# A change to a kernel

A Trainium2 kernel in Tile for eight cores. Each change is traced through the code before it is run; then its result is given, and at the end why.

## The inputs

From the reference program:

~~~python
D_MODEL = 1024
BATCH = 1
SEQ = 1024
DEPTH = 1
GRID_W = 64
N_META = 16
EPS = 1e-6
NA_HEADS = 8
NA_HEAD_DIM = 64
NA_WIDTH = NA_HEADS * NA_HEAD_DIM
NA_WIN_H = 8
NA_WIN_W = 16
HG_HEADS = 4
HG_DK = 128
HG_DV = 128
HG_KDIM = HG_HEADS * HG_DK
HG_VDIM = HG_HEADS * HG_DV
HG_CHUNK = 16
D_FF = 4 * D_MODEL
IN_SPLIT = (NA_WIDTH, NA_WIDTH, NA_WIDTH,
            HG_KDIM, HG_KDIM, HG_KDIM, HG_VDIM, HG_VDIM,
            D_MODEL, D_MODEL)
IN_COLS = sum(IN_SPLIT)
kernel_name = "hybrid_natten_hgrn2_griffin_block"
_drawn_inputs = setup_float32
def setup_float32(seed: int = 0) -> dict:
    key = jax.random.key(0)
    ks = jax.random.split(key, 14)
    f32 = jnp.float32
    nrm = lambda k, shape, s: jax.random.normal(k, shape, f32) * s
    return {
        "x": nrm(ks[0], (BATCH, SEQ, D_MODEL), 1.0),
        "meta_tokens": nrm(ks[1], (N_META, D_MODEL), 1.0),
        "w_in": nrm(ks[2], (DEPTH, D_MODEL, IN_COLS), D_MODEL ** -0.5),
        "w_na_out": nrm(ks[3], (DEPTH, NA_WIDTH, D_MODEL), NA_WIDTH ** -0.5),
        "w_hg_out": nrm(ks[4], (DEPTH, HG_VDIM, D_MODEL), HG_VDIM ** -0.5),
        "w_o": nrm(ks[5], (DEPTH, D_MODEL, D_MODEL), D_MODEL ** -0.5),
        "w_up": nrm(ks[6], (DEPTH, D_MODEL, D_FF), D_MODEL ** -0.5),
        "w_down": nrm(ks[7], (DEPTH, D_FF, D_MODEL), D_FF ** -0.5),
        "norm_mix": 1.0 + nrm(ks[8], (DEPTH, D_MODEL), 0.05),
        "norm_mlp": 1.0 + nrm(ks[9], (DEPTH, D_MODEL), 0.05),
        "norm_final": 1.0 + nrm(ks[10], (D_MODEL,), 0.05),
        "hg_norm": 1.0 + nrm(ks[11], (DEPTH, HG_VDIM), 0.05),
        "na_rpb": nrm(ks[12], (DEPTH, NA_HEADS, 2 * NA_WIN_H - 1, 2 * NA_WIN_W - 1), 0.1),
        "hg_lb_logits": nrm(ks[13], (2, DEPTH + 1, HG_KDIM), 0.5),
    }
def setup_float32(seed=0):
    import zlib
    import numpy as np
    out = dict(_drawn_inputs(seed))
    spreads = {}
    factors = {'hg_norm': 3.246, 'na_rpb': 8.0, 'hg_lb_logits': 3.418}
    for name, (base, spread) in spreads.items():
        noise = np.random.default_rng([zlib.crc32(name.encode()), seed]).standard_normal(out[name].shape)
        drawn = base * np.exp(spread * noise) if base else spread * noise
        out[name] = __import__('jax').numpy.asarray(drawn.astype(out[name].dtype))
    for name, factor in factors.items():
        out[name] = (out[name] * factor).astype(out[name].dtype)
    return out
def setup_inputs():
    return {k: jnp.asarray(v).astype(jnp.bfloat16) for k, v in setup_float32(0).items()}
~~~

## The kernel

This version passes the check below.

~~~python
import numpy as np
import ml_dtypes
import concourse.bass as bass
from concourse import mybir
from concourse.replica_groups import PhysicalAddress, get_dma_mask_from_physical, logical_to_physical_core_id
AF = mybir.ActivationFunctionType
OP = mybir.AluOpType
AX = mybir.AxisListType
BF = mybir.dt.bfloat16
F32 = mybir.dt.float32
U16 = mybir.dt.uint16
GROUPS = [list(range(8))]
EPS = 1e-6
NEG = -1e30
NSLAB = 11
KT_RANGE = [(0, 4), (0, 4), (0, 5), (1, 6), (2, 7), (3, 8), (4, 8), (4, 8)]
def input_shard_spec():
    return {}
def _tables():
    b = ml_dtypes.bfloat16
    eye = np.eye(128, dtype=np.float32)
    w = np.arange(64)[None, :, None]
    c = np.arange(64)[None, None, :]
    d = np.arange(31)[:, None, None]
    g = (w - c + 15 == d).astype(np.float32).reshape(31, 4096)
    jr = np.zeros((15, 17), np.float32)
    for j in range(15):
        jr[j, 1 + j] = 1
    small = np.zeros((2, 128, 78), np.float32)
    for a in range(2):
        for cc in range(64):
            st = min(max(cc - 8, 0), 48)
            for ww in range(64):
                if not (st <= ww < st + 16):
                    small[:, a * 64 + cc, ww] = NEG
        for j in range(10):
            if not (-4 <= (j - 4) - a <= 3):
                small[:, a * 64:(a + 1) * 64, 64 + j] = NEG
    p = np.arange(128)
    msk = np.zeros((2, 128, 6, 32), np.uint16)
    s = np.arange(128)[:, None] % 32
    t = np.arange(32)[None, :]
    for dr in range(2):
        small[dr, :, 74] = 1 - dr
        small[dr, :, 75] = (p // 32) % 2 == dr
        small[dr, :, 76] = (p // 64) % 2 == dr
        msk[dr, :, 0] = (s == t)
        for i, h in enumerate((1, 2, 4, 8, 16)):
            es, et = (s // h) % 2, (t // h) % 2
            msk[dr, :, 1 + i] = (s // (2 * h) == t // (2 * h)) & (es == dr) & (et == 1 - dr)
    return eye.astype(b), g.astype(b), jr.astype(b), small.astype(b), msk
def kernel(tc, ins, outs):
    nc = tc.nc
    out = outs[0]
    perm_np, g_np, jr_np, small_np, msk_np = _tables()
    permd = nc.inline_tensor(perm_np, name="c_perm")
    gd = nc.inline_tensor(g_np, name="c_g")
    jrd = nc.inline_tensor(jr_np, name="c_jr")
    smalld = nc.inline_tensor(small_np, name="c_small")
    mskd = nc.inline_tensor(msk_np, name="c_msk")
    pid = nc.partition_id()
    dirv = pid % 2
    hd = pid // 2
    x = ins["x"][0]
    w_in = ins["w_in"][0]
    wv = w_in.rearrange("(k p) f -> p k f", p=128)
    from contextlib import ExitStack
    with ExitStack() as es:
        es.enter_context(tc.manual_schedule())
        P1 = es.enter_context(tc.sbuf_pool(name="p1", bufs=1))
        slabs = es.enter_context(tc.sbuf_pool(name="slabs", bufs=NSLAB))
        ps = es.enter_context(tc.psum_pool(name="ps", bufs=2))
        PA = es.enter_context(tc.sbuf_pool(name="pa", bufs=1))
        early = ExitStack()
        P2 = early.enter_context(tc.sbuf_pool(name="p2", bufs=1))
        wk = early.enter_context(tc.sbuf_pool(name="wk", bufs=2))
        sm = P1
        def psum(shape, dt, tag, bufs):
            return ps.tile(shape, dt, tag=tag, name="ps_" + tag, bufs=bufs)
        def mm_t():
            return psum([128, 512], F32, "mm", 2)
        nhalf = P1.tile([128, 8], F32, name="nhalf")
        nc.gpsimd.memset(nhalf[:], -0.5)
        perm = P1.tile([128, 128], BF, name="perm")
        xo = P1.tile([128, 1024], BF, name="xo")
        nc.sync.dma_start(out=xo[:], in_=x[bass.ds(pid * 128, 128), :])
        wg = [None] * 5
        wgv = [wv[:, :, 3584 + 512 * j: 4096 + 512 * j] for j in range(5)]
        wg[0] = slabs.tile([128, 8, 512], BF, tag="slab", name="slab", bufs=NSLAB)
        nc.scalar.dma_start(out=wg[0][:, 0:2], in_=wgv[0][:, 0:2])
        aT = PA.tile([128, 8, 8, 128], BF, name="aT", tag="aT")
        aTd = aT[:].rearrange("p r k t -> p r (k t)")
        gather = ExitStack()
        cc = gather.enter_context(tc.collective(replica_groups=GROUPS, shared_outs=[aTd], sems=1))
        nc.sync.dma_start(out=perm[:], in_=permd[:, :])
        I_ = perm[:]
        dumm = P1.tile([128, 512], BF, name="dumm")
        nc.vector.memset(dumm[:], 0.0)
        warm = P1.tile([128, 1], F32, name="warm")
        nc.scalar.activation(warm[:], nhalf[:, 0:1], AF.Tanh)
        gl = P1.tile([18, 128], BF, name="gl")
        nc.scalar.dma_start(out=gl[0:8, :], in_=ins["norm_mix"][0].rearrange("(k p) -> k p", p=128))
        nc.scalar.dma_start(out=gl[8:16, :], in_=ins["norm_mlp"][0].rearrange("(k p) -> k p", p=128))
        nc.scalar.dma_start(
            out=gl[16:18, :], in_=ins["hg_lb_logits"][bass.ds(dirv, 1), :, bass.ds(hd * 128, 128)].rearrange("o l p -> (o l) p"))
        wp = mm_t()
        for i in range(8):
            nc.tensor.matmul(wp[:], lhsT=dumm[:, 0:128], rhs=dumm[:], start=True, stop=True)
        wz = P2.tile([128, 8, 128], BF, name="wz")
        wq = P2.tile([128, 8, 128], BF, name="wq")
        wvi = P2.tile([128, 8, 192], BF, name="wvi")
        wqk = P2.tile([128, 8, 128], BF, name="wqk")
        jr = P2.tile([15, 17], BF, name="jr")
        nc.sync.dma_start(out=jr[:], in_=jrd[:, :])
        G = P2.tile([31, 64, 64], BF, name="G", tag="G")
        rpb = P2.tile([15, 31], BF, name="rpb")
        nc.sync.dma_start(out=rpb[:], in_=ins["na_rpb"][0][bass.ds(pid, 1), :, :].rearrange("o p f -> p (o f)"))
        nc.sync.dma_start(out=G[:], in_=gd[:, :].rearrange("p (w c) -> p w c", c=64))
        nc.sync.dma_start(out=wg[0][:, 2:8], in_=wgv[0][:, 2:8])
        nc.sync.dma_start(out=wz[:], in_=wv[:, :, bass.ds(2048 + dirv * 512 + hd * 128, 128)])
        small = P1.tile([128, 78], BF, name="small")
        nc.sync.dma_start(out=small[:], in_=smalld[bass.ds(dirv, 1), :, :].rearrange("o p f -> p (o f)"))
        msk = P2.tile([128, 6, 32], U16, name="msk")
        nc.sync.dma_start(out=msk[:], in_=mskd[bass.ds(dirv, 1), :, :, :].rearrange("o p a b -> p (o a) b"))
        xm = P2.tile([16, 1024], BF, name="xm")
        nc.sync.dma_start(out=xm[:], in_=ins["meta_tokens"][:, :])
        def slab(src, shape):
            t = slabs.tile(shape, BF, tag="slab", name="slab", bufs=NSLAB)
            nc.sync.dma_start(out=t[:], in_=src)
            return t
        def wg_slab(j):
            wg[j] = slab(wgv[j], [128, 8, 512])
        D = P2.tile([128, 8, 32], BF, name="D")
        nc.gpsimd.memset(D[:], 0.0)
        VI = P2.tile([128, 8, 193], BF, name="VI")
        nc.gpsimd.memset(VI[:, :, 192:193], 1.0)
        VIm = P2.tile([16, 193], BF, name="VIm")
        nc.gpsimd.memset(VIm[:, 192:193], 1.0)
        glT = P1.tile([128, 18], F32, name="glT")
        gmix, gmlp, lg = glT[:, 0:8], glT[:, 8:16], glT[:, 16:18]
        aTo = P2.tile([128, 8, 128], BF, name="aTo")
        aTm = P2.tile([128, 8, 16], BF, name="aTm")
        def rstd_of(ms, n, parts, name):
            v = P1.tile([128, 4], F32, tag="ms", name="ms", bufs=4)
            r = P1.tile([128, 4], F32, tag="rs", name="rs", bufs=6)
            nc.gpsimd.tensor_scalar(out=v[:parts, :n], in0=ms, scalar1=EPS, scalar2=None, op0=OP.add)
            nc.gpsimd.tensor_tensor(out=r[:parts, :n], in0=v[:parts, :n], in1=nhalf[:parts, :n], op=OP.pow)
            return r
        def mean_sq(dst, src, parts, on_act):
            junk = wk.tile([128, 1024], BF, tag="junk%d" % on_act, name="junk", bufs=1)
            if on_act:
                nc.scalar.activation(junk[:parts, :], src, AF.Square, scale=1.0 / 32, accum_out=dst)
            else:
                nc.vector.scalar_tensor_tensor(out=junk[:parts, :], in0=src, scalar=1.0 / 1024, in1=src,
                                               op0=OP.mult, op1=OP.mult, accum_out=dst)
        ssqx = P2.tile([128, 9], F32, name="ssqx")
        def own_tokens():
            junk = wk.tile([128, 1024], BF, tag="junk1", name="junk", bufs=1)
            nc.scalar.activation(junk[:, 0:512], xo[:, 0:512], AF.Square, scale=1.0 / 32, accum_out=ssqx[:, 0:1])
            nc.vector.scalar_tensor_tensor(out=junk[:, 512:1024], in0=xo[:, 512:1024], scalar=1.0 / 1024, in1=xo[:, 512:1024],
                                           op0=OP.mult, op1=OP.mult, accum_out=ssqx[:, 1:2])
            v = P1.tile([128, 4], F32, tag="ms", name="ms", bufs=4)
            r = P1.tile([128, 4], F32, tag="rs", name="rs", bufs=6)
            nc.gpsimd.tensor_scalar(out=v[:, 0:1], in0=ssqx[:, 0:1], scalar1=ssqx[:, 1:2], scalar2=EPS, op0=OP.add, op1=OP.add)
            nc.gpsimd.tensor_tensor(out=r[:, 0:1], in0=v[:, 0:1], in1=nhalf[:, 0:1], op=OP.pow)
            tp0 = psum([128, 18], BF, "tp", 1)
            nc.tensor.transpose(tp0[:], gl[:], perm[:18, :18])
            nc.vector.tensor_copy(glT[:], tp0[:])
            bias_rows()
            xs = P2.tile([128, 1024], BF, name="xs")
            for hh in range(2):
                sl = slice(hh * 512, hh * 512 + 512)
                nc.vector.tensor_scalar(out=xs[:, sl], in0=xo[:, sl], scalar1=r[:, 0:1], scalar2=None, op0=OP.mult)
            tps = []
            for hh in range(2):
                tp = psum([128, 4, 128], BF, ("tp", "hg")[hh], 1)
                for k in range(4):
                    nc.tensor.transpose(tp[:, k, :], xs[:, (4 * hh + k) * 128:(4 * hh + k + 1) * 128], I_)
                tps.append(tp)
            nc.vector.tensor_tensor(out=aTo[:, 0:4, :], in0=tps[0][:], in1=gmix[:, 0:4].unsqueeze(2).to_broadcast([128, 4, 128]), op=OP.mult)
            for k in (6, 7):
                nc.scalar.activation(aTo[:, k, :], tps[1][:, k - 4, :], AF.Copy, scale=gmix[:, k:k + 1])
            nc.vector.tensor_tensor(out=aTo[:, 4:6, :], in0=tps[1][:, 0:2, :], in1=gmix[:, 4:6].unsqueeze(2).to_broadcast([128, 2, 128]), op=OP.mult)
        def x_meta_stat():
            mean_sq(ssqx[:16, 8:9], xm[:], 16, True)
            r = rstd_of(ssqx[:16, 8:9], 1, 16, "m")
            nc.vector.tensor_scalar(out=xm[:], in0=xm[:], scalar1=r[:16, 0:1], scalar2=None, op0=OP.mult)
        def gather_tokens():
            (recv,) = cc.sems
            inc = cc.remote_dma_broadcast_einops(aTd, aTo[:].rearrange("p k t -> p (k t)"), remote_sem=recv, repeat="R p f -> S p R f")
            nc.gpsimd.memset(wq[:, 0, 0:1], 0.0)
            x_meta_stat()
            cc.wait_inc(recv, inc, acquire=[aTd])
            gather.close()
        def x_meta():
            p = psum([128, 8, 16], BF, "tp", 1)
            for k in range(8):
                nc.tensor.transpose(p[:, k, :], xm[:, k * 128:(k + 1) * 128], perm[:16, :16])
            nc.vector.tensor_tensor(out=aTm[:], in0=p[:], in1=gmix.unsqueeze(2).to_broadcast([128, 8, 16]), op=OP.mult)
        a_c = P2.tile([128, 1], F32, name="a_c")
        na_c = P2.tile([128, 1], F32, name="na_c")
        oma = P2.tile([128, 1], F32, name="oma")
        dl = P2.tile([128, 1], F32, name="dl")
        def gate_consts():
            nc.vector.tensor_tensor(out=dl[:], in0=lg[:, 0:1], in1=lg[:, 1:2], op=OP.subtract)
            nc.scalar.activation(dl[:], dl[:], AF.Tanh, scale=0.5)
            nc.vector.tensor_scalar(out=a_c[:], in0=dl[:], scalar1=-0.25, scalar2=0.25, op0=OP.mult, op1=OP.add)
            nc.vector.tensor_scalar(out=na_c[:], in0=a_c[:], scalar1=-1.0, scalar2=None, op0=OP.mult)
            nc.vector.tensor_scalar(out=oma[:], in0=a_c[:], scalar1=-1.0, scalar2=1.0, op0=OP.mult, op1=OP.add)
        f = P2.tile([128, 1040], F32, name="f")
        K = P2.tile([128, 1040], BF, name="K")
        q2 = P2.tile([128, 1024], BF, name="q2")
        Q = P2.tile([128, 1024], BF, name="Q")
        qT = P2.tile([64, 1024], BF, name="qT")
        kT = P2.tile([64, 1040], BF, name="kT")
        def proj(p, w, g):
            for k in range(8):
                nc.tensor.matmul(p[:], lhsT=w[:, k, :], rhs=aT[:, 4 * g:4 * g + 4, k, :], start=(k == 0), stop=(k == 7))
        def zfk(p, c0, n):
            sl = slice(c0, c0 + n)
            th = wk.tile([128, 512], F32, tag="th", name="th", bufs=3)
            nc.scalar.activation(th[:, :n], p[:, :n], AF.Tanh, scale=0.5)
            nc.vector.tensor_scalar(out=f[:, sl], in0=th[:, :n], scalar1=a_c[:], scalar2=oma[:], op0=OP.mult, op1=OP.add)
            nc.gpsimd.tensor_scalar(out=K[:, sl], in0=th[:, :n], scalar1=na_c[:], scalar2=a_c[:], op0=OP.mult, op1=OP.add)
        def qfin(p, g):
            sl = slice(g * 512, g * 512 + 512)
            tq = wk.tile([128, 512], F32, tag="th", name="tq", bufs=3)
            nc.scalar.activation(tq[:], p[:], AF.Tanh, scale=0.5)
            nc.vector.scalar_tensor_tensor(out=q2[:, sl], in0=tq[:], scalar=1.0, in1=p[:], op0=OP.add, op1=OP.mult)
            nc.vector.tensor_tensor(out=Q[:, sl], in0=q2[:, sl], in1=f[:, sl], op=OP.mult)
        FQ = []
        def fill(us):
            while us > 0 and FQ:
                try:
                    us -= next(FQ[0])
                except StopIteration:
                    FQ.pop(0)
        def upto(n):
            while len(FQ) > n:
                fill(0.01)
        def zqk_meta():
            p = mm_t()
            for k in range(8):
                nc.tensor.matmul(p[:, 0:16], lhsT=wz[:, k, :], rhs=aTm[:, k, :], start=(k == 0), stop=(k == 7))
            for k in range(8):
                nc.tensor.matmul(p[:, 16:32], lhsT=wqk[:, k, :], rhs=aTm[:, k, :], start=(k == 0), stop=(k == 7))
            zfk(p, 1024, 16)
            nc.scalar.activation(kT[:, 1024:1040], p[64:128, 16:32], AF.Copy)
            yield 0.45
        def values(j):
            p = mm_t()
            for tt in range(2):
                for k in range(8):
                    nc.tensor.matmul(p[:, tt * 192:(tt + 1) * 192], lhsT=aT[:, 2 * j + tt, k, :],
                                     rhs=wvi[:, k, :], start=(k == 0), stop=(k == 7))
                    if tt * k < 7:
                        yield 0.1
            nc.scalar.activation(VI[:, 2 * j:2 * j + 2, 0:192], p[:, 0:384].rearrange("p (a b) -> p a b", a=2), AF.Copy)
            yield 0.1
        def values_meta():
            p = mm_t()
            for k in range(8):
                nc.tensor.matmul(p[:16, 0:192], lhsT=aTm[:, k, :], rhs=wvi[:, k, :], start=(k == 0), stop=(k == 7))
                if k < 7:
                    yield 0.1
            nc.scalar.activation(VIm[:, 0:192], p[:16, 0:192], AF.Copy)
            yield 0.1
        def qk(c0, n):
            p = mm_t()
            for k in range(8):
                nc.tensor.matmul(p[:, :n], lhsT=wqk[:, k, :],
                                 rhs=aT[:, c0 // 128:c0 // 128 + 4, k, :], start=(k == 0), stop=(k == 7))
                if k < 7:
                    yield n / 2000
            nc.scalar.activation(qT[:, c0:c0 + n], p[0:64, :n], AF.Copy, scale=0.125)
            nc.scalar.activation(kT[:, c0:c0 + n], p[64:128, :n], AF.Copy)
            yield n / 2000
        R = P2.tile([31, 17], BF, name="R")
        def bias_rows():
            p = psum([128, 512], F32, "hg", 1)
            nc.tensor.matmul(p[:31, 0:17], lhsT=rpb[:], rhs=jr[:], start=True, stop=True)
            nc.vector.tensor_copy(R[:], p[:31, 0:17])
        def bias_tables():
            tb = psum([128, 64, 16], F32, "S", 2)
            for w_ in range(64):
                for a in range(2):
                    nc.tensor.matmul(tb[64 * a:64 * a + 64, w_, :], lhsT=G[:, w_, :], rhs=R[:, 1 - a:17 - a], start=True, stop=True,
                                     skip_group_check=True)
                if w_ < 63:
                    yield 0.055
            nc.vector.tensor_tensor(out=T2[:], in0=tb[:].rearrange("p w m -> p m w"),
                                    in1=small[:, 0:64].unsqueeze(1).to_broadcast([128, 16, 64]), op=OP.add)
            nc.vector.tensor_tensor(out=T2i[:], in0=T2[:, 3:13, :], in1=small[:, 64:74].unsqueeze(2).to_broadcast([128, 10, 64]), op=OP.add)
            yield 0.02
        T2 = P2.tile([128, 16, 64], BF, name="T2")
        T2i = P2.tile([128, 10, 64], BF, name="T2i")
        fl = P2.tile([128, 3], F32, name="fl")
        src = dirv
        dst = dirv * (-1) + 1
        Fs = [f] + [P2.tile([128, 1024 >> (l + 1)], F32, name="F%d" % (l + 1)) for l in range(7)]
        tag = ("hg", "tp")
        def tree_ps(g, l, n):
            t = psum([128, 512], F32, tag[g], 1)[:, 0:4 * n] if l % 2 else psum([128, 1024], F32, "S", 2)[:, 0:4 * n]
            return t.rearrange("p (a b) -> p a b", a=4)
        def small_level(g, rhs, mi):
            pl = tree_ps(g, mi, 32)
            for c in range(4):
                for j in range(4):
                    o = g * 512 + c * 128 + 32 * j
                    nc.tensor.matmul(pl[32 * j:32 * j + 32, c, :], lhsT=K[:, o:o + 32], rhs=rhs[:, o:o + 32],
                                     start=True, stop=True, skip_group_check=True)
            return lambda: nc.vector.copy_predicated(D[:, 4 * g:4 * g + 4, :], msk[:, mi, :].unsqueeze(1).to_broadcast([128, 4, 32]), pl[:])
        def level(g, l):
            if l < 0:
                return small_level(g, q2, 0)()
            h = 1 << l
            n = 512 >> l
            cs = slice(4 * g, 4 * g + 4)
            post = None
            if h <= 16:
                post = small_level(g, Q, 1 + l)
            elif h == 32:
                for j in range(4):
                    nc.vector.tensor_copy(A[32 * j:32 * j + 32, cs, 32 * j:32 * j + 32], D[32 * j:32 * j + 32, cs, :])
                pl = tree_ps(g, 6, 32)
                for c in range(4):
                    for j in range(4):
                        o = g * 512 + c * 128
                        nc.tensor.matmul(pl[32 * j:32 * j + 32, c, :], lhsT=K[:, o + 32 * j:o + 32 * j + 32],
                                         rhs=Q[:, o + 32 * (j ^ 1):o + 32 * (j ^ 1) + 32], start=True, stop=True, skip_group_check=True)
                for j in range(4):
                    nc.scalar.activation(A[32 * j:32 * j + 32, cs, 32 * (j ^ 1):32 * (j ^ 1) + 32], pl[32 * j:32 * j + 32, :, :], AF.Copy,
                                         scale=fl[32 * j:32 * j + 32, 1:2])
            else:
                pl = tree_ps(g, 7, 64)
                for c in range(4):
                    for b in range(2):
                        o = g * 512 + c * 128
                        nc.tensor.matmul(pl[64 * b:64 * b + 64, c, :], lhsT=K[:, o + 64 * b:o + 64 * b + 64],
                                         rhs=Q[:, o + 64 * (1 - b):o + 64 * (1 - b) + 64], start=True, stop=True, skip_group_check=True)
                for b in range(2):
                    nc.scalar.activation(A[64 * b:64 * b + 64, cs, 64 * (1 - b):64 * (1 - b) + 64], pl[64 * b:64 * b + 64, :, :], AF.Copy,
                                         scale=fl[64 * b:64 * b + 64, 2:3])
            nb = 512 // (2 * h)
            sl = slice(g * 512, g * 512 + 512)
            qv = Q[:, sl].rearrange("p (b u h) -> p b u h", u=2, h=h)
            kv = K[:, sl].rearrange("p (b u h) -> p b u h", u=2, h=h)
            fv = Fs[l][:, g * n:g * n + n].rearrange("p (b u) -> p b u", u=2)
            def upd(eng, v, ui, fi):
                vu = v[:, :, bass.ds(ui, 1), :]
                eng.tensor_tensor(out=vu, in0=vu, in1=fv[:, :, bass.ds(fi, 1)].unsqueeze(3).to_broadcast([128, nb, 1, h]), op=OP.mult)
            upd(nc.gpsimd, kv, src, dst)
            upd(nc.vector, qv, dst, src)
            if post:
                post()
            nc.vector.tensor_tensor(out=Fs[l + 1][:, g * n // 2:g * n // 2 + n // 2], in0=fv[:, :, 0], in1=fv[:, :, 1], op=OP.mult)
        def meta_state():
            fm = P2.tile([128, 16], F32, name="fm")
            nc.gpsimd.tensor_copy(fm[:], f[:, 1024:1040])
            n = 16
            for l in range(4):
                h = 1 << l
                kv = K[:, 1024:1040].rearrange("p (b u h) -> p b u h", u=2, h=h)
                fv = fm[:, 0:n].rearrange("p (b u) -> p b u", u=2)
                nc.gpsimd.tensor_tensor(out=kv[:, :, 0, :], in0=kv[:, :, 0, :], in1=fv[:, :, 1:2].to_broadcast([128, n // 2, h]), op=OP.mult)
                if l < 3:
                    fn = P2.tile([128, n // 2], F32, name="fm%d" % l)
                    nc.gpsimd.tensor_tensor(out=fn[:], in0=fv[:, :, 0], in1=fv[:, :, 1], op=OP.mult)
                    fm = fn
                    n //= 2
        S = [P2.tile([128, 128], F32, name="S%d" % c, tag="Sst", bufs=3) for c in range(1)]
        KTm = P2.tile([16, 128], BF, name="KTm")
        def state0():
            tp = psum([128, 128], BF, "mm", 2)
            nc.tensor.transpose(tp[:16, :], K[:, 1024:1040], I_)
            nc.vector.tensor_copy(KTm[:], tp[:16, :])
            yield 0.1
        def state0b():
            p = mm_t()
            nc.tensor.matmul(p[:, 0:128], lhsT=KTm[:], rhs=VIm[:, 0:128], start=True, stop=True)
            nc.vector.tensor_scalar(out=S[0][:], in0=p[:, 0:128], scalar1=fl[:, 0:1], scalar2=None, op0=OP.mult)
            nc.scalar.activation(Sb[:, bass.ds(dirv * 7, 1), :], S[0][:].unsqueeze(1), AF.Copy)
            yield 0.1
        def kt(g):
            tp = psum([128, 4, 128], BF, "mm", 2)
            for c in range(4):
                nc.tensor.transpose(tp[:, c, :], K[:, g * 512 + c * 128:g * 512 + (c + 1) * 128], I_)
            nc.vector.tensor_copy(KT[:, 4 * g:4 * g + 4, :], tp[:])
            yield 0.3
        def states():
            pl = psum([128, 8, 128], F32, "S", 2)
            for c in range(8):
                nc.tensor.matmul(pl[:, c, :], lhsT=KT[:, c, :], rhs=VI[:, c, 0:128], start=True, stop=True, skip_group_check=True)
            for j in range(7):
                c = j + dirv * (7 - 2 * j)
                c1 = j + 1 + dirv * (5 - 2 * j)
                S.append(P2.tile([128, 128], F32, name="S%d" % (j + 1), tag="Sst", bufs=3))
                nc.vector.scalar_tensor_tensor(out=S[j + 1][:].unsqueeze(1), in0=S[j][:].unsqueeze(1), scalar=Fs[7][:, bass.ds(c, 1)],
                                               in1=pl[:, bass.ds(c, 1), :], op0=OP.mult, op1=OP.add)
                nc.scalar.activation(Sb[:, bass.ds(c1, 1), :], S[j + 1][:].unsqueeze(1), AF.Copy)
            yield 0.6
        shg = P1.tile([128, 8, 128], BF, name="shg")
        def scan_out(g):
            p = psum([128, 4, 128], F32, "mm", 2)
            for j in range(4):
                c = 4 * g + j
                nc.tensor.matmul(p[:, j, :], lhsT=A[:, c, :], rhs=VI[:, c, 0:128], start=True, stop=False, skip_group_check=True)
                nc.tensor.matmul(p[:, j, :], lhsT=Q[:, c * 128:(c + 1) * 128], rhs=Sb[:, c, :], start=False, stop=True, skip_group_check=True)
                if j < 3:
                    yield 0.14
            nc.vector.tensor_copy(shg[:, 4 * g:4 * g + 4, :], p[:])
            yield 0.14
        sna = P1.tile([128, 8, 64], BF, name="sna")
        at = {}
        def att_a(i):
            t0, t1 = KT_RANGE[i]
            nk = t1 - t0
            wkeys = nk * 128
            sp = psum([128, 1024], F32, "S", 2)
            qs = qT[:, i * 128:(i + 1) * 128]
            tbl = T2i if nk == 5 else T2
            m0 = 0 if nk == 5 else 2 * t0 - 2 * i + 7
            nc.tensor.matmul(sp[:, 0:512], lhsT=I_, rhs=tbl[:, m0:m0 + 8, :], start=True, stop=False, skip_group_check=True)
            nc.tensor.matmul(sp[:, 0:512], lhsT=qs, rhs=kT[:, t0 * 128:t0 * 128 + 512], start=False, stop=True, skip_group_check=True)
            if nk == 5:
                nc.tensor.matmul(sp[:, 512:640], lhsT=I_, rhs=tbl[:, 8:10, :], start=True, stop=False, skip_group_check=True)
                nc.tensor.matmul(sp[:, 512:640], lhsT=qs, rhs=kT[:, t0 * 128 + 512:t0 * 128 + 640], start=False, stop=True, skip_group_check=True)
            nc.tensor.matmul(sp[:, wkeys:wkeys + 16], lhsT=qs, rhs=kT[:, 1024:1040], start=(nk == 4), stop=True, skip_group_check=True)
            nmx = wk.tile([128, 1], F32, tag="nmx", name="nmx", bufs=3)
            nc.vector.tensor_reduce(out=nmx[:], in_=sp[:, 0:wkeys + 16], op=OP.max, axis=AX.X, negate=True)
            pe = wk.tile([128, 656], BF, tag="pe", name="pe", bufs=3)
            nc.scalar.activation(pe[:, 0:wkeys + 16], sp[:, 0:wkeys + 16], AF.Exp, bias=nmx[:])
            at[i] = pe
        def att_b(i):
            t0, t1 = KT_RANGE[i]
            nk = t1 - t0
            wkeys = nk * 128
            pe = at[i]
            bank = psum([128, 1024], BF, tag[i % 2], 1)
            tp = bank[:, 0:768].rearrange("p (a b) -> p a b", a=6)
            for j in range(nk):
                nc.tensor.transpose(tp[:, j, :], pe[:, j * 128:(j + 1) * 128], I_)
            nc.tensor.transpose(tp[:16, nk, :], pe[:, wkeys:wkeys + 16], I_)
            pT = wk.tile([128, 6, 128], BF, tag="pT", name="pT", bufs=2)
            nc.vector.tensor_copy(pT[:, 0:nk, :], tp[:, 0:nk, :])
            nc.scalar.activation(pT[:16, nk, :], tp[:16, nk, :], AF.Copy)
            at[i] = (pT, bank)
        def att_c(i):
            t0, t1 = KT_RANGE[i]
            nk = t1 - t0
            pT, bank = at[i]
            p = bank[:, 768:1024].bitcast(F32)
            for j in range(nk):
                nc.tensor.matmul(p[:, 0:65], lhsT=pT[:, j, :], rhs=VI[:, t0 + j, 128:193], start=(j == 0), stop=False, skip_group_check=True)
            nc.tensor.matmul(p[:, 0:65], lhsT=pT[:16, nk, :], rhs=VIm[:, 128:193], start=False, stop=True, skip_group_check=True)
            rc = wk.tile([128, 1], F32, tag="rc", name="rc", bufs=3)
            nc.vector.reciprocal(rc[:], p[:, 64:65])
            nc.vector.tensor_scalar(out=sna[:, i, :], in0=p[:, 0:64], scalar1=rc[:], scalar2=None, op0=OP.mult)
        Gg = P1.tile([128, 512], BF, name="Gg")
        g2 = P2.tile([128, 512], F32, name="g2")
        gt = P1.tile([128, 2048], BF, name="gt")
        def gate(j):
            p = mm_t()
            if j == 0:
                for k in range(8):
                    nc.tensor.matmul(p[:], lhsT=aTo[:, k, :], rhs=wg[j][:, k, :], start=(k == 0), stop=(k == 7))
                    if k < 7:
                        yield 0.26
                tg = wk.tile([128, 512], F32, tag="th", name="tg", bufs=3)
                nc.scalar.activation(tg[:], p[:], AF.Tanh, scale=0.5)
                nc.vector.scalar_tensor_tensor(out=g2[:], in0=tg[:], scalar=1.0, in1=p[:], op0=OP.add, op1=OP.mult)
            else:
                for q in range(4):
                    for k in range(8):
                        nc.tensor.matmul(p[:, q * 128:(q + 1) * 128], lhsT=wg[j][:, k, q * 128:(q + 1) * 128], rhs=aTo[:, k, :],
                                         start=(k == 0), stop=(k == 7))
                        if q * k < 21:
                            yield 0.066
                nc.scalar.activation(gt[:, (j - 1) * 512:j * 512], p[:], AF.Tanh, scale=0.5)
            yield 0.066
        rna = P1.tile([128, 8, 64], BF, name="rna")
        rhg = P1.tile([128, 8, 128], BF, name="rhg")
        def a2a(dst, src, behind=None):
            with tc.collective(replica_groups=GROUPS, shared_outs=[dst[:]], sems=1) as cc:
                (recv,) = cc.sems
                inc = cc.remote_dma_broadcast_einops(dst[:], src[:], remote_sem=recv, rearrange="R p S f -> S p R f")
                if behind is not None:
                    nc.gpsimd.memset(behind, 0.0)
                cc.wait_inc(recv, inc, acquire=[dst[:]])
        ons = []
        def recurrent():
            rv = rhg[:].rearrange("p (h d) f -> p d h f", d=2)
            po = wk.tile([128, 4, 128], F32, name="po", tag="po", bufs=1)
            nc.gpsimd.tensor_tensor(out=po[:], in0=rv[:, 0, :, :], in1=rv[:, 1, :, :], op=OP.add)
            return po
        def rec2(po):
            ogs = wk.tile([128, 4, 128], F32, name="ogs", tag="th", bufs=3)
            nc.scalar.activation(ogs[:], po[:], AF.Square)
            oG = wk.tile([128, 4, 128], F32, name="oG", tag="th", bufs=3)
            nc.vector.tensor_tensor(out=oG[:].rearrange("p h f -> p (h f)"), in0=po[:].rearrange("p h f -> p (h f)"), in1=Gg[:], op=OP.mult)
            return ogs, oG
        def rec3(ogs):
            ssq4 = P1.tile([128, 4], F32, name="ssq4")
            nc.vector.tensor_reduce(out=ssq4[:], in_=ogs[:], op=OP.add, axis=AX.X)
            v4 = P1.tile([128, 4], F32, name="v4")
            r4 = P1.tile([128, 4], F32, name="r4")
            nc.gpsimd.tensor_scalar(out=v4[:], in0=ssq4[:], scalar1=16.0 / 512, scalar2=16 * EPS, op0=OP.mult, op1=OP.add)
            nc.gpsimd.tensor_tensor(out=r4[:], in0=v4[:], in1=nhalf[:, 0:4], op=OP.pow)
            return r4
        def rec4(oG, r4):
            on = P2.tile([128, 4, 128], BF, name="on")
            nc.vector.tensor_tensor(out=on[:], in0=oG[:], in1=r4[:, 0:4].unsqueeze(2).to_broadcast([128, 4, 128]), op=OP.mult)
            ons.append(on)
        def recurrent2():
            on = ons[0]
            ohT = P2.tile([128, 4, 128], BF, name="ohT")
            tp = psum([128, 4, 128], BF, "mm", 2)
            for k in range(4):
                nc.tensor.transpose(tp[:, k, :], on[:, k, :], I_)
            nc.vector.tensor_copy(ohT[:], tp[:])
            return ohT
        def recurrent3(ohT):
            for hh in range(2):
                sl = slice(hh * 512, hh * 512 + 512)
                yh = mm_t()
                for q in range(4):
                    for k in range(4):
                        nc.tensor.matmul(yh[:, q * 128:(q + 1) * 128], lhsT=whg[:, k, (4 * hh + q) * 128:(4 * hh + q + 1) * 128],
                                         rhs=ohT[:, k, :], start=(k == 0), stop=(k == 3))
                        if q * k < 9:
                            yield 0.066
                nc.vector.scalar_tensor_tensor(out=m2[:, sl], in0=gt[:, 1024 + hh * 512:1536 + hh * 512], scalar=1.0, in1=yh[:],
                                               op0=OP.add, op1=OP.mult)
                yield 0.066
        m2 = P1.tile([128, 1024], F32, name="m2")
        xoT = P1.tile([128, 1024], BF, name="xoT")
        xTg = P1.tile([128, 1024], F32, name="xTg")
        gmh = P1.tile([128, 8], F32, name="gmh")
        def x_own_T():
            tp = psum([128, 8, 128], BF, "mm", 2)
            for k in range(8):
                nc.tensor.transpose(tp[:, k, :], xo[:, k * 128:(k + 1) * 128], I_)
                if k < 7:
                    yield 0.066
            nc.vector.tensor_copy(xoT[:], tp[:].rearrange("p a b -> p (a b)"))
            nc.gpsimd.tensor_tensor(out=xTg[:].rearrange("p (a b) -> p a b", a=8), in0=xoT[:].rearrange("p (a b) -> p a b", a=8),
                                    in1=gmlp.unsqueeze(2).to_broadcast([128, 8, 128]), op=OP.mult)
            nc.gpsimd.tensor_scalar(out=gmh[:], in0=gmlp, scalar1=0.5, scalar2=None, op0=OP.mult)
            yield 0.066
        def send_hg():
            w2n = w2[:, 1]
            a2a(rhg, shg, w2n[:, 0, 0:1])
            nc.sync.dma_start(out=w2n, in_=wuv[:, :, 2048:2560])
            wup.append(w2n)
            wup.extend(slab(wuv[:, :, 512 * j:512 * j + 512], [128, 8, 512]) for j in (5, 6))
            nc.gpsimd.tensor_tensor(out=Gg[:], in0=g2[:], in1=hgn[:], op=OP.mult)
            yield 0.01
        if True:
            FQ.append(bias_tables())
            own_tokens()
            gather_tokens()
            nc.gpsimd.tensor_copy(fl[:], small[:, 74:77])
            gate_consts()
        nc.sync.dma_start(out=wq[:], in_=wv[:, :, bass.ds(1536 + hd * 128, 128)])
        nc.sync.dma_start(out=wqk[:, :, 0:64], in_=wv[:, :, bass.ds(pid * 64, 64)])
        nc.sync.dma_start(out=wqk[:, :, 64:128], in_=wv[:, :, bass.ds(512 + pid * 64, 64)])
        nc.sync.dma_start(out=wvi[:, :, 0:128], in_=wv[:, :, bass.ds(3072 + hd * 128, 128)])
        nc.sync.dma_start(out=wvi[:, :, 128:192], in_=wv[:, :, bass.ds(1024 + pid * 64, 64)])
        hgn = P1.tile([128, 512], BF, name="hgn")
        nc.sync.dma_start(out=hgn[:], in_=ins["hg_norm"][0:1, :].to_broadcast([128, 512]))
        gfin = P1.tile([128, 1024], BF, name="gfin")
        nc.sync.dma_start(out=gfin[:], in_=ins["norm_final"][:].unsqueeze(0).to_broadcast([128, 1024]))
        wg_slab(3)
        wg_slab(4)
        whg = slab(ins["w_hg_out"][0].rearrange("(k p) f -> p k f", p=128), [128, 4, 1024])
        wg_slab(1)
        wg_slab(2)
        wna = slab(ins["w_na_out"][0].rearrange("(k p) f -> p k f", p=128), [128, 4, 1024])
        wov = ins["w_o"][0].rearrange("(k p) f -> p k f", p=128)
        wo = [slab(wov[:, 4 * j:4 * j + 4, :], [128, 4, 1024]) for j in range(2)]
        wuv = ins["w_up"][0].rearrange("(k p) f -> p k f", p=128)
        wup = [slab(wuv[:, :, 512 * j:512 * j + 512], [128, 8, 512]) for j in range(3)]
        upto(0)
        AKS = P2.tile([128, 3, 8, 128], BF, name="AKS", tag="G")
        A, KT, Sb = AKS[:, 0], AKS[:, 1], AKS[:, 2]
        FQ += [gate(0)]
        upto(0)
        x_meta()
        FQ += [x_own_T()]
        upto(0)
        pz = mm_t()
        proj(pz, wz, 0)
        zfk(pz, 0, 512)
        pq = mm_t()
        proj(pq, wq, 0)
        qfin(pq, 0)
        pz = mm_t()
        proj(pz, wz, 1)
        zfk(pz, 512, 512)
        level(0, -1)
        level(0, 0)
        pq = mm_t()
        proj(pq, wq, 1)
        level(0, 1)
        qfin(pq, 1)
        FQ += [qk(0, 512), qk(512, 512), zqk_meta(), values(0), values(1), values_meta(), values(2), state0(), values(3), state0b()]
        fill(0.8 if i < 5 else 0.6)
        level(0, 2)
        fill(0.5)
        level(1, -1)
        level(0, 3)
        fill(0.5)
        level(1, 0)
        for l in range(4, 7):
            fill(0.5)
            level(0, l)
            fill(0.5)
            level(1, l - 3)
        for l in range(4, 7):
            fill(0.9)
            level(1, l)
        meta_state()
        fill(0.9)
        upto(7)
        FQ += [kt(0), kt(1), states(), gate(3), scan_out(0), scan_out(1), send_hg(), gate(4), gate(1), gate(2)]
        rec = {}
        for i in range(10):
            if i < 8:
                att_a(i)
            if i == 8:
                FQ.append(recurrent3(recurrent2()))
            fill(0.8 if i < 5 else 0.6)
            if i == 5:
                rec["po"] = recurrent()
            if i == 6:
                rec["r4"] = rec3(rec["s"][0])
            if 0 < i < 9:
                att_b(i - 1)
                fill(0.8 if i < 5 else 0.6)
            if i == 5:
                rec["s"] = rec2(rec["po"])
            if i == 7:
                rec4(rec["s"][1], rec["r4"])
            if i > 1:
                if i == 2:
                    upto(11)
                    w2 = PA.tile([128, 2, 8, 512], BF, name="w2", tag="aT")
                    wup.append(w2[:, 0])
                    nc.sync.dma_start(out=w2[:, 0], in_=wuv[:, :, 1536:2048])
                att_c(i - 2)
        t = slabs.tile([128, 8, 512], BF, tag="slab", name="slab", bufs=NSLAB)
        a2a(rna, sna, t[:, 0, 0:1])
        nc.sync.dma_start(out=t[:], in_=wuv[:, :, 3584:4096])
        wup.append(t)
        fill(100)
        wp = mm_t()
        def dummies(n):
            for _ in range(n):
                nc.tensor.matmul(wp[:], lhsT=dumm[:, 0:128], rhs=dumm[:], start=True, stop=True)
        dummies(2)
        early.close()
        P3 = es.enter_context(tc.sbuf_pool(name="p3", bufs=1, reuse_waits="tile"))
        wk = P3
        wdv = ins["w_down"][0].rearrange("(k p) f -> p k f", p=128)
        wdn = []
        for j in range(3):
            t = P3.tile([128, 4, 1024], BF, name="wdn%d" % j)
            nc.sync.dma_start(out=t[:], in_=wdv[:, 4 * j:4 * j + 4, :])
            wdn.append(t)
        wdn += [slab(wdv[:, 4 * j:4 * j + 4, :], [128, 4, 1024]) for j in range(3, 8)]
        onT = P3.tile([128, 4, 128], BF, name="onT")
        pv = psum([128, 4, 128], BF, "tp", 1)
        for k in range(4):
            nc.tensor.transpose(pv[:, k, :], rna[:, 2 * k:2 * k + 2, :].rearrange("p a b -> p (a b)"), I_)
        nc.scalar.activation(onT[:], pv[:], AF.Copy)
        dummies(2)
        mixT = P3.tile([128, 1024], BF, name="mixT")
        for hh in range(2):
            yn = psum([128, 512], F32, ("tp", "hg")[hh], 1)
            for q in range(4):
                for k in range(4):
                    nc.tensor.matmul(yn[:, q * 128:(q + 1) * 128], lhsT=wna[:, k, (4 * hh + q) * 128:(4 * hh + q + 1) * 128],
                                     rhs=onT[:, k, :], start=(k == 0), stop=(k == 3))
            sls = [slice(hh * 512 + v * 256, hh * 512 + v * 256 + 256) for v in range(2)]
            m1s = [P3.tile([128, 256], F32, name="m1", tag="m1", bufs=4) for v in range(2)]
            for v in range(2):
                nc.vector.scalar_tensor_tensor(out=m1s[v][:], in0=gt[:, sls[v]], scalar=1.0, in1=yn[:, v * 256:v * 256 + 256], op0=OP.add, op1=OP.mult)
            nc.vector.tensor_tensor(out=mixT[:, sls[0]], in0=m1s[0][:], in1=m2[:, sls[0]], op=OP.add)
            nc.gpsimd.tensor_tensor(out=mixT[:, sls[1]], in0=m1s[1][:], in1=m2[:, sls[1]], op=OP.add)
        hps = [psum([128, 2, 4, 128], F32, "S", 2) for _ in range(2)]
        hp = [hps[c // 4][:, (c % 4) // 2, c % 2, :] for c in range(8)]
        mT = P3.tile([128, 8, 128], BF, name="mT")
        for kk in range(2):
            for c in range(8):
                for k in range(4 * kk, 4 * kk + 4):
                    nc.tensor.matmul(hp[c], lhsT=wo[kk][:, k % 4, c * 128:(c + 1) * 128], rhs=mixT[:, k * 128:(k + 1) * 128],
                                     start=(k == 0 and c % 2 == 0), stop=(k == 7), skip_group_check=True)
                if kk == 1 and c % 4 == 3:
                    for d in range(c - 3, c + 1):
                        nc.vector.scalar_tensor_tensor(out=mT[:, d, :], in0=hp[d], scalar=gmh[:, d:d + 1], in1=xTg[:, d * 128:(d + 1) * 128],
                                                       op0=OP.mult, op1=OP.add)
        h = P3.tile([128, 1024], BF, name="h")
        hT = P3.tile([128, 1024], BF, name="hT")
        u2 = P3.tile([128, 32, 128], BF, name="u2")
        hs = P3.tile([128, 1], F32, name="hs")
        r2 = P3.tile([128, 1], F32, name="r2")
        for j in range(8):
            p = mm_t()
            for k0 in ((0, 4) if j == 0 else (0,)):
                for q in range(4):
                    for k in range(k0, k0 + 4 if j == 0 else 8):
                        nc.tensor.matmul(p[:, q * 128:(q + 1) * 128], lhsT=wup[j][:, k, q * 128:(q + 1) * 128], rhs=mT[:, k, :],
                                         start=(k == 0 and (j > 0 or q == 0)), stop=(k == 7), skip_group_check=(j == 0))
            r = P3.tile([128, 512], F32, tag="relu", name="relu", bufs=2)
            nc.scalar.activation(r[:], p[:], AF.Relu)
            nc.vector.tensor_tensor(out=u2[:, 4 * j:4 * j + 4, :].rearrange("p a b -> p (a b)"), in0=r[:], in1=r[:], op=OP.mult)
            if j == 0:
                for b in range(4):
                    sl = slice(b * 256, b * 256 + 256)
                    nc.vector.scalar_tensor_tensor(out=hT[:, sl], in0=hps[b // 2][:, b % 2, 0:2, :].rearrange("p a b -> p (a b)"), scalar=0.5,
                                                   in1=xoT[:, sl], op0=OP.mult, op1=OP.add)
            if j == 2:
                tp = psum([128, 1024], BF, "tp", 1)
                for c in range(8):
                    nc.tensor.transpose(tp[:, c * 128:(c + 1) * 128], hT[:, c * 128:(c + 1) * 128], I_)
                junk = P3.tile([128, 1024], BF, tag="junk", name="junk", bufs=1)
                nc.scalar.activation(h[:], tp[:], AF.Copy)
                nc.scalar.activation(junk[:], h[:], AF.Square, scale=1.0 / 32, accum_out=hs[:])
        nc.vector.tensor_scalar(out=r2[:], in0=hs[:], scalar1=EPS, scalar2=None, op0=OP.add)
        nc.vector.reciprocal(r2[:], r2[:])
        every = P3.tile([128, 8, 1024], BF, name="every")
        rfs = P3.tile([128, 8], F32, name="rfs")
        nc.gpsimd.memset(every[:], 0.0)
        nc.gpsimd.memset(rfs[:], 0.0)
        hg = P3.tile([128, 1024], BF, name="hg")
        h2 = m2
        fs = P3.tile([128, 4], F32, name="fs")
        fv = P3.tile([128, 1], F32, name="fv")
        rf = P3.tile([128, 1], F32, name="rf")
        dps = [psum([128, 512], F32, "tp", 1), psum([128, 512], F32, "S", 2), psum([128, 512], F32, "S", 2)]
        pieces = [(0, 512), (512, 384), (896, 128)]
        with tc.collective(replica_groups=GROUPS, shared_outs=[every[:], rfs[:]], sems=5) as cc:
            def to_first(dst, src, sem, sent, most=16, late=()):
                for arm in tc.SwitchCoreId([mybir.EngineType.Pool]):
                    rank = arm.logical % 8
                    here = arm.logical - rank
                    def phys(r):
                        return logical_to_physical_core_id(here + r, node_id_4=arm.node_id_4, trn_type="TRN2")
                    def lanes(r):
                        m = get_dma_mask_from_physical(phys(r), phys(0))
                        kept = [b for b in range(16) if m >> b & 1][:most]
                        return sum(1 << b for b in kept)
                    if rank:
                        pa = PhysicalAddress.from_phys(phys(0), node_id=arm.node_id_4)
                        cc.remote_dma(dst(rank), src, remote_sem=sem, dma_engine_mask=lanes(rank), pid=pa.pnc, routing_id=pa.rid,
                                      local_sem=sent)
                        counts[arm].append(lanes(rank).bit_count())
                        if late:
                            cc.wait_inc(sent, sum(counts[arm]), acquire_for_writing=late, block_collective=True)
                    else:
                        cc.wait_entry_barrier(synchronizes=[dst(r) for r in range(1, 8)])
                        cc.wait_inc(sem, sum(lanes(r).bit_count() for r in range(1, 8)), acquire=[dst(r) for r in range(1, 8)])
            counts = [[] for _ in range(512)]
            for i, (c0, n) in enumerate(pieces):
                sl = slice(c0, c0 + n)
                dp = dps[i][:, 0:n]
                for j in range(8):
                    for q in range(4):
                        nc.tensor.matmul(dp, lhsT=u2[:, 4 * j + q, :], rhs=wdn[j][:, q, sl],
                                         start=(j == 0 and q == 0), stop=(j == 7 and q == 3))
                nc.vector.scalar_tensor_tensor(out=h2[:, sl], in0=dp, scalar=r2[:], in1=h[:, sl], op0=OP.mult, op1=OP.add)
                junk = P3.tile([128, 512], BF, tag="junk2", name="junk2", bufs=1)
                nc.scalar.activation(junk[:, 0:n], h2[:, sl], AF.Square, scale=1.0 / 32, accum_out=fs[:, i:i + 1])
                nc.vector.tensor_tensor(out=hg[:, sl], in0=h2[:, sl], in1=gfin[:, sl], op=OP.mult)
                if i == 1:
                    nc.vector.scalar_tensor_tensor(out=fs[:, 3:4], in0=fs[:, 0:1], scalar=EPS, in1=fs[:, 1:2], op0=OP.add, op1=OP.add)
                to_first(lambda r, sl=sl: every[:, r, sl], hg[:, sl], cc.sems[i], cc.sems[4])
            nc.vector.tensor_tensor(out=fv[:], in0=fs[:, 2:3], in1=fs[:, 3:4], op=OP.add)
            nc.gpsimd.tensor_tensor(out=rf[:], in0=fv[:], in1=nhalf[:, 0:1], op=OP.pow)
            to_first(lambda r: rfs[:, r:r + 1], rf[:], cc.sems[3], cc.sems[4], most=4, late=[hg[:], rf[:]])
        outv = out[0].rearrange("(r p) f -> p r f", p=128)
        fo = P3.tile([128, 1024], BF, name="fo")
        nc.vector.tensor_scalar(out=fo[:], in0=hg[:], scalar1=rf[:], scalar2=None, op0=OP.mult)
        nc.sync.dma_start(out=outv[:, 0], in_=fo[:])
        for r in range(1, 8):
            if r % 3 == 2:
                nc.scalar.activation(every[:, r], every[:, r], AF.Copy, scale=rfs[:, r:r + 1])
            else:
                nc.vector.tensor_scalar(out=every[:, r], in0=every[:, r], scalar1=rfs[:, r:r + 1], scalar2=None, op0=OP.mult)
            nc.sync.dma_start(out=outv[:, r], in_=every[:, r])
~~~

## The check

Each version is built for the chip and then run in the instruction-level simulator with its race detector on. The run must end, and the outputs must be finite and agree with the reference within bounds. A version can fail by a data race, a semaphore race, a deadlock, NaN or inf, wrong values, a read of memory that it has not written, or a refusal by the build. The simulator fills memory that was never written with NaN and refuses most reads of bytes that still belong to an earlier tile. Tile gives a tile its slot at its first write; tiles of one tag take their slots in the order in which the code first writes them, while other ready work may be reordered; a deadlock over slots is found when the kernel is built.

## Change 1, to the kernel above

~~~diff
--- before.py
+++ after.py
@@ -229,12 +229,20 @@
             nc.vector.scalar_tensor_tensor(out=q2[:, sl], in0=tq[:], scalar=1.0, in1=p[:], op0=OP.add, op1=OP.mult)
             nc.vector.tensor_tensor(out=Q[:, sl], in0=q2[:, sl], in1=f[:, sl], op=OP.mult)
         FQ = []
+        GQ = []
+        owed = [0.0]
         def fill(us):
-            while us > 0 and FQ:
+            while us > 0 and (FQ or GQ):
+                q = FQ if FQ and (owed[0] <= 0 or not GQ) else GQ
                 try:
-                    us -= next(FQ[0])
+                    c = next(q[0])
+                    us -= c
+                    if q is GQ:
+                        owed[0] -= c
                 except StopIteration:
-                    FQ.pop(0)
+                    q.pop(0)
+                    if q is FQ:
+                        owed[0] = 0.33
         def upto(n):
             while len(FQ) > n:
                 fill(0.01)
@@ -611,6 +619,7 @@
         level(0, 3)
         fill(0.5)
         level(1, 0)
+        GQ += [gate(3), gate(4), gate(1), gate(2)]
         for l in range(4, 7):
             fill(0.5)
             level(0, l)
@@ -622,28 +631,30 @@
         meta_state()
         fill(0.9)
         upto(7)
-        FQ += [kt(0), kt(1), states(), gate(3), scan_out(0), scan_out(1), send_hg(), gate(4), gate(1), gate(2)]
+        FQ += [kt(0), kt(1), states(), scan_out(0), scan_out(1), send_hg()]
         rec = {}
         for i in range(10):
             if i < 8:
                 att_a(i)
-            if i == 8:
+            if i == 9:
                 FQ.append(recurrent3(recurrent2()))
             fill(0.8 if i < 5 else 0.6)
-            if i == 5:
+            if i == 6:
                 rec["po"] = recurrent()
-            if i == 6:
+            if i == 7:
                 rec["r4"] = rec3(rec["s"][0])
             if 0 < i < 9:
                 att_b(i - 1)
                 fill(0.8 if i < 5 else 0.6)
-            if i == 5:
+            if i == 4:
+                upto(0)
+            if i == 6:
                 rec["s"] = rec2(rec["po"])
-            if i == 7:
+            if i == 8:
                 rec4(rec["s"][1], rec["r4"])
             if i > 1:
                 if i == 2:
-                    upto(11)
+                    upto(7)
                     w2 = PA.tile([128, 2, 8, 512], BF, name="w2", tag="aT")
                     wup.append(w2[:, 0])
                     nc.sync.dma_start(out=w2[:, 0], in_=wuv[:, :, 1536:2048])
~~~

### Trace

1. The hunks in order.
   - `fill` gains a second queue `GQ` and a debt `owed`. Both queues emit generators that use PSUM tag `mm` (2 slots).
   - `GQ += [gate(3), gate(4), gate(1), gate(2)]` is placed after `level(1, 0)`. It touches `wg[j]`, `aTo` and `gt`.
   - The later `FQ +=` loses its four gates and keeps `kt`, `states`, `scan_out`, `send_hg`.
   - `recurrent3(recurrent2())` moves from i=8 to 9, `recurrent` 5→6, `rec3` 6→7, `rec2` 5→6, `rec4` 7→8.
   - `upto(0)` is added at i=4, and `upto(11)` becomes `upto(7)`.

2. Queue logic. If FQ is non-empty, `owed[0] > 0` and GQ is non-empty, GQ is chosen. If GQ is empty, FQ is chosen. If FQ is empty, GQ is chosen. The loop condition `(FQ or GQ)` excludes both being empty, so `q[0]` always exists. Each GQ yield lowers `owed`, so `upto` cannot spin for ever: either the debt is paid or GQ drains. `FQ +=` and `GQ +=` extend in place in the scope that owns the lists, so `q is FQ` stays true. This closes.

3. Cost of a gate with j>0. The yields with `q * k < 21` number 8, 8, 8 and 7, plus the final one: 32 steps of 0.066, or 2.11. A debt of 0.33 buys 5 or 6 steps, so one gate stays open across several FQ units. The PSUM question follows from this.

4. Can the two `mm` slots run short? A middle trip: gate(3) holds one slot with its first quarter written, and `values(0)` takes the other. `values(0)` ends with its ACT copy into `VI`. Five gate matmuls follow, then `values(1)` writes a third `mm` tile.
   - Live at that point are gate(3) and the finished `values(0)`. The release of `values(0)` needs only the ACT copy already emitted, which needs only earlier matmuls.
   - If the slot just released is handed out, the PE waits for the ACT copy and proceeds. If slots were handed out in strict rotation, `values(1)` would need gate(3)'s slot while gate(3)'s remaining matmuls stand behind it on the PE, and that would be a cycle.
   - Tile takes a slot at first write from a pool of free slots, so the freed slot serves and no cycle forms.
   - The allocator's code under `manual_schedule` is not printed, so this remains the chief risk.

5. Is there ever a third open `mm` tile? During the tree levels after `qfin(pq, 1)` the inline code uses `hg`, `tp` and `S` only. `att_a` uses `S`; `att_b` and `att_c` use `tp`/`hg`. `states` uses `S`. The only inline `mm` user after GQ starts is `recurrent2()` at i=9. FQ was emptied at i=4, so at most one gate is open there. Its tile is evacuated by `tensor_copy(ohT...)` before `recurrent3` takes another. The bound of two open tiles holds.

6. Do interleaved accumulation groups clear each other's bits? The Trainium skill (PSUM) says that a starting matmul clears the bits of its whole bank over the quadrants written. Gate quarters share a bank, but each quarter finishes its 8 matmuls before the next starts, and clearing leaves the data alone. The FQ unit interleaved with it sits in the other `mm` slot, or in `S`, hence another bank. No group is damaged.

7. Does `recurrent3` read `gt[:, 1024:2048]` before gates 3 and 4 write it? The single queue used to force that order. Now the budget decides, so it has to be counted.
   - After `upto(0)` at i=4 FQ is empty, so the fills at i=5, 6, 7 and 8 go to GQ alone: two of 0.6 each, 4.8 in all. Gates 3 and 4 need 4.22.
   - Before that, up to sixteen FQ completions each bought about 0.33. Even fourteen give 4.6, so about 9.4 is available against 8.45 for all four gates.
   - Both needed gates, and very probably all four, are emitted before i=9. Their ACT writes precede the read, and dependency tracking orders them. Gates 1 and 2 are read only after `fill(100)`. This closes.

8. Does `zqk_meta` still precede `meta_state`? `meta_state` rescales the K columns that `zqk_meta` writes. Ahead of it in FQ stand qk(0) and qk(1), about 2.05 each. GQ can take 0.33 at once, for the debt left from `x_own_T`, and again after each unit that finishes once GQ is filled, so `zqk_meta` begins by roughly 5.2. The fills before `meta_state` are 0.6 (`i` is 7 there from the warm-up loop), 0.5, 0.5, then 3.0 and 2.7: 7.3. It precedes. `state0` must come after: `values(0)`, `values(1)`, `values_meta` and `values(2)` stand before it, and the extra GQ share only delays it. Both orders hold.

9. `upto(7)` at i=2. At most seven old units remain (`values(0)` to `state0b`), and six are added: 13. Reaching 7 leaves `state0b` and the six. The old 17 down to 11 left `state0b` and ten. The same work is therefore finished: all `values` and `values_meta`. The `aT` slot may then pass to `w2`, and `att_c(0)` finds its `VI` and `VIm`.

10. Could `send_hg` run before `w2` exists? The FQ budget after `zqk_meta` up to that point is about 3.65 + 4.0, less the GQ debts. From `values(0)` through `scan_out(1)` the cost is about 9.7 (7.4, then 0.6, 0.6 and 1.1). So `send_hg` comes after i=2, and before the end of `upto(0)` at i=4. `wup` keeps its order: index 3 from i=2, 4 to 6 from `send_hg`, 7 from the last slab.

11. The recurrent chain. `rec["po"]` is set at i=6 before `rec2` at i=6; `rec["s"]` is read by `rec3` at i=7 and `rec4` at i=8; `ons[0]` is appended at i=8 and read at i=9. `rhg` is received inside `send_hg`, now certainly emitted by i=4. The collective order (gather, `rhg`, `rna`, final) is the same on every core.

12. Slab slots and queues. `wup` 5 and 6 need released weight slabs. If gate(4) is emitted after those DMAs, only the sync queue waits, and gate(4)'s weights were queued earlier on it. The PE waits on nothing behind them. The last slab's memset on Pool may wait for `recurrent3`, whose PE and DVE work needs no later Pool instruction. No cycle closes.

13. `S` slots. `states` takes one while an `att_a` tile may hold the other; that one is released by its max and exp, already emitted. During `upto(0)` at i=4 the banks of att_b(2) and att_b(3) stay in `tp` and `hg`, which no remaining FQ unit uses. This closes.

14. Weighing. No certain fault emerged. The riskiest new access is the gate's `mm` tile held across several FQ units. It is closed by two open tiles at most and by allocation from free slots; a rotating allocator would turn it into a build deadlock. The next risk, `gt` read in `recurrent3`, is closed by the 4.8 of fill at i=5 to 8. The forecast is a pass, with deadlock as the main alternative.

Verdict before the run: it passes the check (chance of passing: 71 in 100).

### Result

The version passed the check.

## Why change 1 passed

A near version read memory that it had not written, or went out of bounds:

~~~text
concourse.bass_interp.WorkerFailure: Worker process crashed during simulation: 1 (exit code 1), 2 (exit code 1), 3 (exit code 1), 4 (exit code 1), 5 (exit code 1), 6 (exit code 1), 7 (exit code 1), 8 (exit code 1)
Worker 1 raised RuntimeError: Attempt to read data for sbuf tensor rhg_207 (id: 60) accessed memory that's uninitialized
(The other workers' errors are in this exception's `raised`, and on stderr.)
~~~

From that version to this one:

~~~diff
--- before.py
+++ after.py
@@ -637,17 +637,19 @@
             if i < 8:
                 att_a(i)
-            if i == 8:
+            if i == 9:
                 FQ.append(recurrent3(recurrent2()))
             fill(0.8 if i < 5 else 0.6)
-            if i == 5:
+            if i == 6:
                 rec["po"] = recurrent()
-            if i == 6:
+            if i == 7:
                 rec["r4"] = rec3(rec["s"][0])
             if 0 < i < 9:
                 att_b(i - 1)
                 fill(0.8 if i < 5 else 0.6)
-            if i == 5:
+            if i == 4:
+                upto(0)
+            if i == 6:
                 rec["s"] = rec2(rec["po"])
-            if i == 7:
+            if i == 8:
                 rec4(rec["s"][1], rec["r4"])
             if i > 1:
~~~

The weakest place is `rhg`. `recurrent()` reads it with a Pool add, and the only thing that fills it is the `a2a(rhg, shg, ...)` inside the generator `send_hg`, emitted only when `fill` reaches it. `wait_inc` with `acquire=[dst[:]]` only declares the count, and of this core's reads and writes of `dst` only those emitted after it wait for that count, so the read must be emitted after `send_hg`.

The line that keeps it right is `upto(0)` at `i == 4`: it empties `FQ`, `send_hg` included, before `recurrent()` at `i == 6`.

The near version lacked it and called `recurrent()` at `i == 5`. After `upto(7)` at `i == 2`, `FQ` owes state0b 0.1, kt 0.6, states 0.6 and scan_out 1.12, 2.42 in all, and about seven gate shares of 0.33 (2.31) interleave: about 4.7 before `send_hg`. The fills up to that read are 1.6 + 1.6 + 0.6 = 3.8, apart from overshoot. So `recurrent()` was emitted first, and the message names that buffer: `rhg_207` "accessed memory that's uninitialized".

In the kernel before the change one queue without gate shares carried `send_hg`, with gate(3) the only one of the four gates ahead of it. No run of the move to `i == 6` alone is shown; `upto(0)` makes the order independent of the budget.

On a chip. No chip run of this version is shown, and a pass in the simulator leaves that open.

The trace in hindsight. The forecast was right. Step 11 decided it, with step 10: `send_hg` is emitted by i=4 and `recurrent()` follows at i=6. The near run confirms that this order mattered, although step 14 ranked the `mm` slots and `gt` above it. One statement is false in the letter: step 5 calls `recurrent2()` the only inline `mm` user after GQ starts, but `wp = mm_t()` and the tiles of the `wup` loop also take `mm`; they come after `fill(100)` has emptied both queues, so the bound of two open tiles stands. Recounted: 32 yields of 0.066 make 2.11 per gate, the fills at i=5 to 8 make 4.8, and values(0) through scan_out(1) cost 9.72.

Step 4 rested on the unprinted allocator; the pass settles that the build finds no slot cycle in `mm`. The doubts of steps 7 and 12 about `gt` and the slab slots close too, in the simulator.

To carry over. When a second work queue takes part of a filler's budget, check each inline reader of what a queued generator produces: either a forced drain such as `upto(0)` stands before the read, or the budget has to be counted again with the second queue's shares, because the old count no longer places the generator.
